# A change to a kernel

A Trainium2 kernel in raw Bass. Each change is traced through the code before it is run; then its result is given, and at the end why.

## The inputs

From the reference program:

~~~python
D_MODEL = 1024
BATCH = 1
SEQ = 256
DEPTH = 2
GRID_W = 64
N_MIXERS = 2
NA_HEADS = 16
NA_HEAD_DIM = D_MODEL // NA_HEADS
NA_KH = 8
NA_KW = 16
DA_HEADS = 8
DA_HEAD_DIM = D_MODEL // (2 * DA_HEADS)
Q_BLOCK = 128
T5_BUCKETS = 32
T5_MAX_DIST = 128
D_FF = 2816
CONV_WIDTH = 3
PLE_DIM = 256
N_NORMS = 5
N_A_LAYERS = (DEPTH + 1) // 2
N_B_LAYERS = DEPTH // 2
EPS = 1e-6
DEPTH_2 = 1
HG_HEADS = 4
HG_KDIM = 128
HG_VDIM = 128
HG_FDIM = HG_HEADS * HG_KDIM
HG_WIDTH = HG_HEADS * HG_VDIM
CHUNK = 64
MLA_HEADS = 4
Q_LORA = 256
KV_LORA = 128
NOPE_DIM = 128
ROPE_DIM = 64
V_DIM = 128
QK_DIM = NOPE_DIM + ROPE_DIM
MLA_WIDTH = MLA_HEADS * V_DIM
QBLOCK = 128
ROPE_THETA = 10000.0
MIX_WIDTH = HG_WIDTH + MLA_WIDTH
IN_SIZES = (HG_FDIM, HG_FDIM, HG_WIDTH, HG_WIDTH, Q_LORA, KV_LORA, ROPE_DIM)
IN_WIDTH = sum(IN_SIZES)
_drawn_inputs = setup_inputs
def setup_inputs(seed=0):
    out = dict(first_inputs(seed))
    for name, value in second_inputs(seed + 1).items():
        if name != "x":
            out[name + "_2"] = value
    return out
def setup_inputs(seed=0):
    import zlib
    import numpy as np
    out = dict(_drawn_inputs(seed))
    spreads = {}
    factors = {'ffn_conv_b': 3.507,
     'ln_ffn1_2': 8.0,
     'ln_mix_2': 6.291,
     'hg_out_norm_2': 26.36,
     'q_a_norm_2': 8.0,
     'kv_a_norm_2': 24.4,
     'ln_ffn2_2': 27.742,
     'ln_ple_2': 64.0,
     'ln_final_2': 8.238,
     'p_2': 3.441,
     'w_ple_gate_2': 5.162,
     'w_ple_proj_2': 3.444}
    for name, (base, spread) in spreads.items():
        noise = np.random.default_rng([zlib.crc32(name.encode()), seed]).standard_normal(out[name].shape)
        drawn = base * np.exp(spread * noise) if base else spread * noise
        out[name] = __import__('jax').numpy.asarray(drawn.astype(out[name].dtype))
    for name, factor in factors.items():
        out[name] = (out[name] * factor).astype(out[name].dtype)
    return out
~~~

## The kernel

This version passes the check below. Parts that the changes do not touch are left out, as marked.

~~~python
from contextlib import ExitStack
import math
import numpy as np
import concourse.bass as bass
from concourse import mybir
ALU = mybir.AluOpType
ACT = mybir.ActivationFunctionType
F32 = mybir.dt.float32
F32R = mybir.dt.float32r
I32 = mybir.dt.int32
AX = mybir.AxisListType
P = 128
S = 256
T = S // P
D = 1024
KT = D // P
BANK = 512
# ... lines 18 to 26 left out
WORK = 4
NA_HEADS, NA_DIM = 16, 64
# ... lines 29 to 31 left out
BUCKET_LO = [0, 1, 2, 3, 4, 5, 6, 7, 8, 12, 16, 23, 32, 46, 64, 91, S]
# ... lines 33 to 40 left out
PHASES = ["na", "ffn", "ple", "da", "ffn", "ple", "glu", "mix", "glu", "ple"]
UNSCALED = [1, 4, 6, 7, 8]
GAIN = [0, 8, 16, 24, 32, 40, 48, 56, 64, 72]
G_QA, G_SUBLN, N_VEC = 80, 83, 84
N_EARLY = 56
N_CONV = 3 * FT + FT
# ... lines 47 to 54 stand in the diff
    slabs = []
    G = {}
    H = {}
    B = {}
    count = {"g": 0, "h": 0, "used": 0, "down": 0, "acc": 0, "x": 0}
    evacuations, FREE = [0] * WORK, []
    ev = []
    E = {}
    cols = [0, 0]
    X = {}
    ACC = {}
    def stage(name, groups, steps=()):
        G[name] = count["g"]
        for i in range(groups):
            if i in steps:
                FREE.append(("split", count["h"] + max(n for n, at in enumerate(steps) if at == i) + 1))
            else:
                evacuations[count["g"] % WORK] += 1
                FREE.append(("read", evacuations[count["g"] % WORK]))
            count["g"] += 1
        count["h"] += len(steps)
        H[name] = count["h"]
# ... lines 77 to 81 left out
    def t_slab(mat, c0, g):
        add(mat[:, c0:c0 + 256].rearrange("(k p) n -> p k n", p=P), KT, 256, ("bank", g))
    def n_slab(mat, kh, c0, n, key):
        add(mat[kh * 512:(kh + 1) * 512, c0:c0 + n].rearrange("(k p) n -> p k n", p=P), 4, n, key)
    def acc_slabs(mat, ph):
        a = ACC[ph] = count["acc"]
        count["acc"] += 5 if PHASES[ph] == "ple" else 4
        if PHASES[ph] in ("na", "da", "mix"):
# ... lines 90 to 94 left out
    def norm_stage(ph, t):
        if PHASES[ph] != "ple" and ph not in UNSCALED:
            count["x"] += 2
            X[f"n{ph}.{t}"] = count["x"]
        stage(f"n{ph}.{t}", 2 if PHASES[ph] == "ple" else 0, (0, 1) * 4)
# ... lines 100 to 104 left out
    def normalized(name):
        count["x"] += 1
        X[name] = count["x"]
    for t in range(T):
        event(f"pre0.{t}", 1, None, 2, 2)
    for ph, kind in enumerate(PHASES):
        layer = ph // 3 if ph < 6 else 0
        if kind == "ple":
            stage(f"pp{ph}", 3)
        norm_stage(ph, 0)
        if ph == 0:
            stage("vec", 1)
        B[ph] = len(slabs)
        if kind in ("na", "da"):
            mat = w["na_w_qkv" if kind == "na" else "da_w_qkv"][0]
            wo = w["na_w_o" if kind == "na" else "da_w_o"][0]
            if kind == "na":
                norm_stage(ph, 1)
            for name in BANK_ORDER[ph].split():
                if name == "n1":
                    norm_stage(ph, 1)
                elif name == "taps":
                    stage("taps", 1)
                elif name[0] == "o":
                    if kind == "da":
                        for part, n in ("", DA_HEADS - 4), (".third", 2), (".last", 2):
                            event(f"o{ph}.{name[1]}{part}", n, 1.0 / 128, n)
                        for t in range(T):
# ... lines 133 to 139 stand in the diff
                if i in COLUMN_SLABS[ph]:
                    n = COLUMN_SLABS[ph].index(i)
                    t_slab(mat, n % 2 * D + 256 * (n // 2), G[f"c{ph}.{2 * n + 1}"])
                else:
                    half = 0 if i < VALUE_SLABS[ph][1] else 1
                    kh = i - VALUE_SLABS[ph][half]
                    n_slab(mat, kh, 2 * D + half * 512, 512, "used" if kh == 0 else ("bank", G[f"v{ph}.{half}.1"]))
            B[f"wo{ph}"] = len(slabs)
            acc_slabs(wo, ph)
        elif kind in ("ffn", "glu"):
            norm_stage(ph, 1)
            stage(f"up{ph}", 2 * EARLY_UP)
            if PHASES[ph + 1] == "ple":
                stage(f"pT{ph + 1}", 1, (0,))
            stage(f"late_up{ph}", 2 * (FT - EARLY_UP))
            if kind == "ffn":
                a, a0, b, b0, c = w["ffn_w_in"][layer], 0, w["ffn_w_in"][layer], F, w["ffn_w_out"][layer]
            elif ph == 6:
# ... lines 158 to 162 left out
            for j in range(STEPS):
# ... lines 164 to 166 left out
                for i in [j - 1] * (j > 0) + [j] * (j == STEPS - 1):
                    count["down"] += 2 if i < STEPS - 1 else 4
                    add(c[i * FB:(i + 1) * FB, :].rearrange("(k p) n -> p k n", p=P), 2, D,
                        ("down", count["down"]))
        elif kind == "ple":
            pr = w["ple_w_proj"][layer] if ph < 6 else w["w_ple_proj_2"][0]
            ga = w["ple_w_gate"][layer] if ph < 6 else w["w_ple_gate_2"][0]
            stage(f"last_pp{ph}", 1)
            norm_stage(ph, 1)
            add(pr.rearrange("(k p) n -> p k n", p=P), 2, D, ("bank", G[f"last_pp{ph}"]))
            acc_slabs(ga, ph)
        else:
# ... lines 179 to 184 left out
            stage("c0", 1)
# ... lines 186 to 188 left out
            stage("hf0", 1)
            stage("c1", 1)
            stage("hf1", 1)
            for c0, n, bank in ((4 * HGW, QLORA + KVLORA + ROPE, "c1"), (HGW, HGW, "hf1")):
                for kh in range(2):
                    n_slab(win, kh, c0, n, "used" if kh == 0 else ("bank", G[bank]))
            stage("m", 2, (0, 1) * 3)
            stage("hq0", 1)
            t_slab(win, 0, G["hq0"])
            stage("q", 4)
            add(w["w_q_up_2"][0].rearrange("(k p) n -> p k n", p=P), 2, MLA_HEADS * QK, ("bank", G["q"] + 3))
            stage("kn", 2)
            stage("vm", 2)
            add(w["w_kv_up_2"][0].rearrange("(k p) n -> p k n", p=P), 1, MLA_HEADS * (NOPE + VD),
                ("bank", G["vm"] + 1))
            stage("hq1", 1)
            t_slab(win, 256, G["hq1"])
            stage("qt", 4)
            stage("cum", 2)
            stage("kt", 2)
            stage("hi", 2)
            for kh in range(2):
                n_slab(win, kh, 2 * HGW, HGW, "used" if kh == 0 else ("bank", G["hi"] + 1))
            for kh in range(2):
                n_slab(win, kh, 3 * HGW, HGW, "used" if kh == 0 else ("gate", T))
            for u in range(MLA_HEADS):
                stage(f"T7.{u}", 1)
                if u == MLA_HEADS - 1:
                    stage("lev0", 2)
                stage(f"V7.{u}", 1)
            stage("omla", 2, (0, 1))
            for i in LEVEL_ORDER[1:]:
                stage(f"lev{i}", 2)
            stage("cross", 1)
            stage("ho", 2)
            stage("om", 2, (0, 1))
            B["wo7"] = len(slabs)
            acc_slabs(w["w_out_2"][0], ph)
        if kind in ("na", "da"):
# ... lines 228 to 235 left out
def two_blocks(nc, w, out):
    slabs, G, H, B, EV, E, X, ACC, FREE, n_cols = plan(w)
    n_slabs = len(slabs)
    ctx = ExitStack()
    with ctx:
# ... lines 241 to 250 left out
        xn = sb("xn", [P, T, D])
        pts7 = sb("pts7", [P, 2, BANK])
        hT_both = sb("hT_both", [P, KT, 2, S], F32R)
        hT_hi, hT_lo = hT_both[:, :, 0, :], hT_both[:, :, 1, :]
        aux_hi = sb("aux_hi", [P, 4, S], F32R)
        aux_lo = sb("aux_lo", [P, 4, S], F32R)
# ... lines 257 to 270 left out
        rinv = sb("rinv", [P, 4, 4])
# ... lines 272 to 287 left out
        qT, kT, vtok = z(0, 2048, (KT, S)), z(2048, 4096, (KT, S)), z(4096, 6144, (T, D))
        bias = z(6144, 9216, (8, 384))
        wmask = z(12504, 12568)
        rpb, sc, pts = z(7680, 9432), z(9432, 11480, (4, BANK)), z(11480, 12504, (2, BANK))
# ... lines 292 to 320 left out
        bank_free = [sem(f"bank_free{i}") for i in range(WORK)]
# ... lines 322 to 332 left out
        xn_ready, x_ready = sem("xn_ready"), sem("x_ready")
        part_hi, part_ready = sem("part_hi"), sem("part_ready")
        s_full, s_free, max_done = sem("s_full"), sem("s_free"), sem("max_done")
        exp_done, w_ready = sem("exp_done"), sem("w_ready")
# ... lines 337 to 351 left out
        def full(eng, g):
            eng.wait_ge(bank_full[g % WORK], g // WORK + 1)
        def evacuated(eng, g):
            kind, n = FREE[g]
            if kind == "split":
                eng.wait_ge(part_ready, n)
            else:
                eng.wait_ge(bank_free[g % WORK], n)
# ... lines 360 to 381 left out
        def over(ap, n):
            return bass.AP(ap.tensor, ap.offset, [*ap.ap, [0, n]])
        def backwards(ap):
            step, n = ap.ap[-1]
            return bass.AP(ap.tensor, ap.offset + step * (n - 1), [*ap.ap[:-1], [-step, n]])
        def window2(ap):
            return bass.AP(ap.tensor, ap.offset, [ap.ap[0], [P, 2], [1, S]])
        def bank(g, a=None):
            v = work[:, g % WORK, :]
            return v if a is None else v.rearrange("p (a b) -> p a b", a=a)
# ... lines 392 to 399 left out
        def split_done(eng, ph, t, k):
            eng.wait_ge(part_ready, H[f"n{ph}.{t}"] - 8 + split_order(ph).index(k) + 1)
# ... lines 402 to 413 left out
        UNITS = 8
        units_before = {0: 0, 3: UNITS, 7: 2 * UNITS}
# ... lines 416 to 434 left out
        def _(sp):
# ... lines 436 to 445 left out
            for i, (t, q) in enumerate(((0, 0), (0, 1), (1, 1))):
                half = slice(q * 512, (q + 1) * 512)
                sp.wait_ge(out_ready, i + 1)
                sp.dma_start(out[0, t * P:(t + 1) * P, half], xn[:, t, half]).then_inc(stored, 16)
            sp.wait_ge(stored, 16 * 2 * T)
        @block.gpsimd
        def _(pool):
# ... lines 453 to 523 left out
            for b in range(16):
                lo, hi = BUCKET_LO[b], BUCKET_LO[b + 1]
# ... lines 526 to 534 left out
            for ph in range(1, 10):
# ... lines 536 to 542 left out
                if ph == 7:
# ... lines 544 to 567 left out
                    pool.wait_ge(s_full, units_before[7] + MLA_HEADS)
# ... lines 569 to 584 left out
        def _(act):
# ... lines 586 to 608 left out
            def split(dst, src, scale=1.0):
                act.activation(dst, src, ACT.Copy, scale=scale).then_inc(part_hi, 1)
            def tile_parts(ph, t, steps=range(8)):
                if ph < 10:
                    for i in steps:
                        if i >= 2:
                            act.wait_ge(part_ready, H[f"n{ph}.{t}"] - 8 + i - 1)
# ... lines 616 to 722 left out
            def evac(g, dst, src, func=ACT.Copy):
                full(act, g)
                act.activation(dst, src, func).then_inc(bank_free[g % WORK], 1)
            def exps(ph, u, n, slot, maps, sc=sc):
                act.wait_ge(max_done, units_before[ph] + u + 1)
                for i in range(2 * maps):
                    tile = sc[:, slot + i // 2, (i % 2) * S:(i % 2) * S + S]
                    act.activation(tile, tile, ACT.Exp, bias=stat[:, u % 4, i:i + 1],
                                   accum_out=rsum[:, u % 4, i:i + 1]).then_inc(exp_done, 1)
            def unit_exps(ph, u):
                exps(ph, u, UNITS, 2 * (u % 2), 2)
            def weights_turned(ph, u):
                if ph == 0:
                    if 0 < u < 7:
                        full(act, G[f"V0.{u - 1}"])
                    for j in range(2):
                        dst = pts[:, j, :] if u < 7 else sc[:, j, :]
                        evac(G[f"T0.{u}"] + j, dst, bank(G[f"T0.{u}"] + j))
                else:
                    if u >= 2:
                        full(act, G[f"V{ph}.{u - 2}"])
                    g = G[f"T{ph}.{u}"]
                    evac(g, pts[:, u % 2, :], bank(g))
            def head_squares(ph, u):
                g, c = G[f"V{ph}.{u}"], E[f"o{ph}.{u // 4}"][1]
                full(act, g)
                for a in range(2):
                    col = c + 2 * (u % 4) + 1 - a
                    act.activation(bank(g)[:, S + a * P:S + (a + 1) * P], bank(g)[:, a * P:(a + 1) * P], ACT.Square,
                                   scale=rinv[:, u % 4, a:a + 1], accum_out=ssq[:, col:col + 1]).then_inc(sq_done, 1)
# ... lines 753 to 758 stand in the diff
                    for t in range(T):
                        src, ks, tile = output_half(ph, q, t, j)
                        if j == 0:
                            full(act, G[f"o{ph}.{q}"] + t)
                        else:
                            act.wait_ge(part_ready, H[f"o{ph}.{q}"] - 3 + t)
                        split(hi[:, ks, tile], src, subg[:, 0:1] if ph == 3 else 1.0)
            def columns_out(ph, n):
                g, f = G[f"c{ph}.{n}"], n // 4 * 2 + n % 2
                if n // 2 % 2 == 0:
                    evac(g, backwards(qT[:, f, :].rearrange("p (t c) -> p t c", t=T)),
# ... lines 770 to 772 left out
            def values_out(ph, half, t):
                g = G[f"v{ph}.{half}.{t}"]
                evac(g, vtok[:, t, half * 512:(half + 1) * 512], bank(g))
            def attention0():
# ... lines 777 to 781 left out
                feed(b + 5)
                unit_exps(0, 1)
                weights_turned(0, 0)
                values_out(0, 0, 0)
                values_out(0, 0, 1)
# ... lines 787 to 811 stand in the diff
                unit_exps(0, 4)
                unit_exps(0, 5)
                columns_out(0, 13)
                columns_out(0, 14)
                weights_turned(0, 4)
                feed(b + 15)
# ... lines 818 to 829 stand in the diff
                values_out(3, 0, 0)
                feed(b + 5)
                values_out(3, 0, 1)
                columns_out(3, 0)
                columns_out(3, 1)
# ... lines 835 to 864 left out
                output_parts(3, 0)
# ... lines 866 to 887 left out
                output_parts(3, 1)
# ... lines 889 to 891 left out
            def weights_turned7(u):
                if u >= 2:
                    full(act, G[f"V7.{u - 2}"])
                g = G[f"T7.{u}"]
                evac(g, pts7[:, u % 2, :].rearrange("p (a b) -> p a b", a=4), bank(g, 4))
            def ffn(ph, kind):
                b, c0, d0 = B[ph], B[f"tiles{ph}"], B[f"down{ph}"]
                feed(b + 3)
                for c in range(FT):
                    j, g = c // 2, up_bank(ph, c)
                    if c == EARLY_UP and ple_next(ph):
                        full(act, G[f"pT{ph + 1}"])
                        split(aux_hi[:, 2:4, :], bank(G[f"pT{ph + 1}"], 2))
# ... lines 905 to 908 left out
                    elif c < FT - 1:
                        feed(b + 3 * j + 5)
                    act.wait_ge(conv_done, c0 + c + 1)
# ... lines 912 to 917 left out
                    elif c == FT - 1:
# ... lines 919 to 921 left out
                    act.wait_ge(hid_done, c0 + c + 1)
                    act.activation(aux_hi[:, c % 2, :], hid32[:, c % 2, :], ACT.Copy).then_inc(hid_hi_done, 1)
# ... lines 924 to 951 left out
            def gains(src, n):
                act.dma_start(gb[:, 0:n], bass.AP(src.tensor, src.offset, [[0, P], [1, n]])).then_inc(gb_loaded, 16)
            def mixer(b):
# ... lines 955 to 965 left out
                def forget(t):
# ... lines 967 to 970 left out
                    act.activation(kin[:, t, :], bank(g), ACT.Sigmoid, scale=minus_r[:, t:t + 1])\
                        .then_inc(bank_free[g % WORK], 1)
# ... lines 973 to 990 left out
                for i in range(3):
                    for t in range(T):
                        if i == 0:
                            full(act, G["m"] + t)
                        else:
                            act.wait_ge(part_ready, H["m"] - 6 + 2 * i - 1 + t)
# ... lines 997 to 1023 left out
                for t in range(T):
                    full(act, G["hi"] + t)
                    act.activation(hv[:, t, :], bank(G["hi"] + t), ACT.Copy, scale=root(t))\
                        .then_inc(bank_free[(G["hi"] + t) % WORK], 1)
# ... lines 1028 to 1068 left out
            act.dma_start(z(11864, 12120), bass.AP(w["da_lambda"].tensor, 0, [[0, P], [1, 256]])).then_inc(lam_loaded, 16)
# ... lines 1070 to 1106 left out
            act.activation(xn[:, 1, 0:512], xn[:, 1, 0:512], ACT.Copy, scale=rstd[:, c:c + 1]).then_inc(out_half, 1)
            act.wait_ge(out_half, 1)
            act.dma_start(out[0, P:2 * P, 0:512], xn[:, 1, 0:512]).then_inc(stored, 16)
        @block.vector
        def _(dve):
# ... lines 1112 to 1135 left out
            def split(lo, src, hi, n, gain=None):
                dve.wait_ge(part_hi, n)
                if gain is None:
                    ins = dve.tensor_tensor(lo, src, hi.bitcast(F32), ALU.subtract)
                else:
                    ins = dve.scalar_tensor_tensor(out=lo, in0=src, scalar=gain, in1=hi.bitcast(F32),
                                                   op0=ALU.mult, op1=ALU.subtract)
                ins.then_inc(part_ready, 1)
# ... lines 1144 to 1149 left out
            def normed(ph, t):
                if f"n{ph}.{t}" in X:
                    i, c = E[f"pre{ph}.{t}"]
                    dve.wait_ge(rstd_done, i + 1)
                    for q in range(2):
                        half = slice(q * 512, (q + 1) * 512)
                        dve.tensor_scalar(xn[:, t, half], x[:, t, half], rstd[:, c:c + 1], None, ALU.mult)\
                            .then_inc(xn_ready, 1)
# ... lines 1158 to 1217 left out
            def scaled_columns(c0, c1):
                if c0 == 512:
                    dve.wait_ge(x_quarter, 3)
                else:
                    dve.wait_ge(x_ready, 4 * 9 + 3 + (c0 > 512))
                dve.tensor_tensor(xn[:, 1, c0:c1], x[:, 1, c0:c1], gb[:, c0:c1], ALU.mult).then_inc(out_scaled, 1)
# ... lines 1224 to 1235 left out
            def gated_end(ph):
# ... lines 1237 to 1268 left out
                if ph == 9:
                    scaled_columns(768, D)
# ... lines 1271 to 1285 left out
            def expand(u):
# ... lines 1287 to 1291 left out
                dve.tensor_tensor(dst.rearrange("p h (s c) -> p h s c", s=6),
                                  bass.AP(src.tensor, src.offset, [src.ap[0], [219, 2], [RPB_W, 6], [1, 64]]),
                                  bass.AP(wmask[:, :].tensor, wmask[:, :].offset,
                                          [wmask[:, :].ap[0], [0, 2], [0, 6], [1, 64]]), ALU.add).then_inc(table_ready, 1)
            def scores(ph, u):
                u0, base, slot = units_before[ph], score_bank(u), 2 * (u % 2)
                dve.wait_ge(s_full, u0 + u + 1)
                if u >= 2:
                    full(dve, last(ph, "T", u - 2))
                if ph == 0:
                    dve.wait_ge(table_ready, u + 1)
                for j in range(2):
                    table = bias[:, 2 * (u % 2) + j, :] if ph == 0 else bias[:, u, :]
                    ins = dve.scalar_tensor_tensor(out=sc[:, slot + j, :].rearrange("p (a b) -> p a b", a=2),
# ... lines 1306 to 1309 left out
                dve.tensor_reduce(stat[:, u % 4, 0:4], sc[:, slot:slot + 2, :].rearrange("p s (a b) -> p (s a) b", a=2),
                                  AX.X, ALU.max, negate=True).then_inc(max_done, 1)
            def weights(ph, u):
                dve.wait_ge(exp_done, exps_before(ph) + 4 * (u + 1))
                link(dve.reciprocal(rinv[:, u % 4, :], rsum[:, u % 4, :]))
                link(dve.scalar_tensor_tensor(out=coef[:, u % 4, :], in0=rinv[:, u % 4, 2:4], scalar=lamc[:, 3:4],
                                              in1=rsum[:, u % 4, 0:2], op0=ALU.mult, op1=ALU.mult))
                s = 2 * (u % 2)
                for a in range(2):
                    ins = dve.scalar_tensor_tensor(out=sc[:, s, a * S:(a + 1) * S],
# ... lines 1320 to 1335 stand in the diff
                for u in range(4 * q, 4 * q + 4):
                    evacuated(dve, G[f"V{ph}.{u}"])
                link(dve.tensor_tensor(grow[:, :, :], rstd[:, c:c + DA_HEADS].rearrange("p (h t) -> p h t", t=T),
                                       backwards(rinv[:, :, 0:2]), ALU.mult))
                for t in range(T):
                    v = xn[:, t, q * 512:(q + 1) * 512].rearrange("p (h c) -> p h c", h=4)
                    dve.tensor_tensor(v, v, over(grow[:, :, t], P), ALU.mult).then_inc(xn_ready, 1)
            def output_parts(ph, q):
                hi, lo = (aux_hi, aux_lo) if q == 0 else (hT_hi, hT_lo)
                for j in range(2):
                    for t in range(T):
                        src, ks, tile = output_half(ph, q, t, j)
                        split(lo[:, ks, tile], src, hi[:, ks, tile], H[f"o{ph}.{q}"] - 3 + 2 * j + t,
                              subg[:, 0:1] if ph == 3 else None)
            def attention0():
                b = B[0]
                feed(b + 3)
                expand(0)
                scores(0, 0)
# ... lines 1355 to 1396 stand in the diff
                feed(b + 6)
                scores(3, 0)
                scores(3, 1)
                weights(3, 0)
                feed(b + 7)
# ... lines 1402 to 1411 left out
                output_parts(3, 0)
# ... lines 1413 to 1425 left out
                output_parts(3, 1)
                feed(b + 18)
            def scores7(u):
                u0 = units_before[7]
# ... lines 1430 to 1434 left out
                dve.tensor_reduce(stat[:, u % 4, 0:2], sc7[:, u, :].rearrange("p (a b) -> p a b", a=2),
                                  AX.X, ALU.max, negate=True).then_inc(max_done, 1)
            def output7(u):
                g = G[f"V7.{u}"]
                dve.wait_ge(exp_done, exps_before(7) + 2 * (u + 1))
                link(dve.reciprocal(rinv[:, u % 4, 0:2], rsum[:, u % 4, 0:2]))
                full(dve, g)
                col = u * VD + HGW
                for a in range(2):
                    ins = dve.tensor_scalar(xn[:, 1 - a, col:col + VD], bank(g)[:, a * VD:(a + 1) * VD],
                                            rinv[:, u % 4, a:a + 1], None, ALU.mult)
                ins.then_inc(bank_free[g % WORK], 1)
# ... lines 1447 to 1459 left out
            def ffn(ph, kind):
                b, c0, d0 = B[ph], B[f"tiles{ph}"], B[f"down{ph}"]
                layer = ph // 3
                def hidden_lo(c):
                    dve.wait_ge(hid_hi_done, c0 + c + 1)
                    dve.tensor_tensor(aux_lo[:, c % 2, :], hid32[:, c % 2, :], aux_hi[:, c % 2, :].bitcast(F32),
                                      ALU.subtract).then_inc(hid_ready, 1)
                for c in range(FT):
                    g, j = up_bank(ph, c), c // 2
                    if c == EARLY_UP and ple_next(ph):
                        split(aux_lo[:, 2:4, :], bank(G[f"pT{ph + 1}"], 2), aux_hi[:, 2:4, :], H[f"pT{ph + 1}"])
                    full(dve, g)
                    src, hid = gsum[:, c % 2, :], hid32[:, c % 2, :]
                    dve.tensor_reduce(src, bank(g).rearrange("p (e s) -> p s e", e=2), AX.X, ALU.add)\
                        .then_inc(bank_free[g % WORK], 1)
                    evacuated(dve, g)
# ... lines 1476 to 1491 left out
                    if c >= 2:
# ... lines 1493 to 1495 left out
                        dve.wait_ge(hid_hi_done, c0 + c - 1)
                    full(dve, g + 1)
                    dve.tensor_reduce(hid, bank(g + 1).rearrange("p (e s) -> p s e", e=2), AX.X, ALU.add)\
                        .then_inc(bank_free[(g + 1) % WORK], 1)
                    evacuated(dve, g + 1)
                    dve.wait_ge(act_done, c0 + c + 1)
# ... lines 1502 to 1544 left out
            def mixer(b):
                def latents(t):
# ... lines 1547 to 1552 left out
                    dve.tensor_scalar(cn[:, t, QLORA:384], bank(g)[:, QLORA:384], rstd[:, c:c + 1], rstd[:, r:r + 1],
                                      ALU.mult, ALU.mult)\
                        .then_inc(bank_free[g % WORK], 1)
# ... lines 1556 to 1586 left out
                def gather(i):
                    for q in range(2):
# ... lines 1589 to 1593 left out
                        dve.copy_predicated(A[:, 4 * q:4 * q + 4, :], bass.AP(m.tensor, m.offset, [m.ap[0], [0, 4], [1, P]]),
                                            bank(g, 4)).then_inc(bank_free[g % WORK], 1)
                def query(i):
# ... lines 1597 to 1599 left out
                    dve.tensor_tensor(hq[:, 2 * i:2 * i + 2, :], bank(g, 2),
                                      bass.AP(rb7.tensor, rb7.offset, [rb7.ap[0], [0, 2], [1, S]]), ALU.mult)\
                        .then_inc(bank_free[g % WORK], 1)
# ... lines 1603 to 1659 left out
                d3, o3 = [v.rearrange("p (h t) -> p h t", h=4) for v in (dec[1], qk[7])]
                dve.tensor_tensor(o3[:, :, P:S], hq[:, :, P:S], d3[:, :, P:S], ALU.mult)
                dve.tensor_tensor(o3[:, :, 0:P], hk[:, :, 0:P], d3[:, :, 0:P], ALU.mult).then_inc(qk_ready, 1)
# ... lines 1663 to 1666 left out
                def gated(t):
# ... lines 1668 to 1670 left out
                    dve.tensor_tensor(v.rearrange("p (h c) -> p h c", h=4), bank(g, 4),
                                      over(rstd[:, c:c + 4], P), ALU.mult).then_inc(bank_free[g % WORK], 1)
                    evacuated(dve, g)
                    link(dve.tensor_tensor(v, v, gb[:, 0:HGW], ALU.mult))
                    dve.tensor_tensor(v, v, gate[:, t, :], ALU.mult).then_inc(xn_ready, 1)
# ... lines 1676 to 1682 left out
            dve.tensor_copy(vecT[:, 0:KT], bank(g)[:, 0:KT]).then_inc(bank_free[g % WORK], 1)
            normed(0, 0)
            evacuated(dve, g)
            def lambdas():
                dve.wait_ge(lam_loaded, 16)
                link(dve.tensor_tensor(lamp, lamr[:, :, 0, :], lamr[:, :, 1, :], ALU.mult))
                dve.tensor_reduce(lamc[:, 0:2], lamp, AX.X, ALU.add).then_inc(lam_sum, 1)
            def rotary():
# ... lines 1691 to 1702 left out
                c1 = 6.28125
                c2 = float(np.round((2 * math.pi - c1) * 2 ** 21) / 2 ** 21)
                c3 = 2 * math.pi - c1 - c2
# ... lines 1706 to 1718 left out
            def taps_out():
# ... lines 1720 to 1726 left out
                dve.tensor_copy(vecT[:, KT:N_EARLY], bank(g)[:, 2 * N_CONV + N_VEC - N_EARLY + KT:2 * N_CONV + N_VEC])\
                    .then_inc(bank_free[g % WORK], 1)
# ... lines 1729 to 1749 left out
            dve.tensor_scalar(xn[:, 1, 512:D], xn[:, 1, 512:D], rstd[:, c:c + 1], None, ALU.mult).then_inc(out_ready, 1)
        @block.tensor
        def _(pe):
# ... lines 1753 to 1764 left out
            def cols(i, n=P):
                return slice(i * n, (i + 1) * n)
# ... lines 1767 to 1779 left out
            def turn_x(ph, t):
# ... lines 1781 to 1791 left out
                for q in range(2):
# ... lines 1793 to 1798 left out
                    else:
                        pe.wait_ge(xn_ready, X[f"n{ph}.{t}"] - 1 + q)
# ... lines 1801 to 1828 left out
            def rows(g, n, width):
                for kh in range(2):
                    v = slab(n + kh)
                    for t in range(T):
# ... lines 1833 to 1838 left out
                        elif t == 1:
                            ins.then_inc(used, 1)
            def value_rows(ph, half, kh, t):
# ... lines 1842 to 1850 left out
                elif t == 1:
# ... lines 1852 to 1858 left out
            def gate_pieces(ph, n):
                for t in range(T):
                    for i in range(4 if t == 0 else 2):
# ... lines 1862 to 1870 left out
                        elif t == 1:
# ... lines 1872 to 1876 left out
                for j in range(2):
# ... lines 1878 to 1881 left out
                    for kh in range(2):
# ... lines 1883 to 1888 left out
                        elif j == 1:
# ... lines 1890 to 1897 left out
            def first_columns():
                v = w_hi[:, 0, :].rearrange("p (k n) -> p k n", k=KT)
                pe.wait_ge(hi_done, 1)
                for c in range(2):
                    b = open_bank(pe, G[f"c0.{c}"])
                    for k in BLOCKS:
                        if c == 0:
                            split_done(pe, 0, 1, k)
                        for part in (hT_hi, hT_lo):
                            pe.matmul(b[:, 0:S], v[:, k, cols(c)], part[:, k, :], start=k == 0 and part is hT_hi, stop=False)
                v = slab(0)[1]
                for c in range(2):
                    g = G[f"c0.{c}"]
                    for k in range(KT):
                        ins = pe.matmul(work[:, g % WORK, 0:S], v[:, k, cols(c)], hT_hi[:, k, :],
                                        start=False, stop=k == KT - 1)
                    ins.then_inc(bank_full[g % WORK], 1)
            def unit_scores(ph, u):
                for i in range(2):
                    evacuated(pe, G[f"c{ph}.{4 * (u // 2) + 2 * i + u % 2}"])
                if u >= 2:
                    pe.wait_ge(s_free, units_before[ph] + u - 1)
                for a in range(2):
                    for j in range(2):
                        p = slice(j * 64, j * 64 + 64)
                        ins = pe.matmul(acc[:, score_bank(u) + j, cols(a, S)], qT[p, u, cols(1 - a)], kT[p, u, :],
                                        start=True, stop=True)
                ins.then_inc(s_full, 1)
# ... lines 1926 to 1956 stand in the diff
                    pe.wait_ge(s_free, units_before[ph] + UNITS - 1 + t)
# ... lines 1958 to 1964 stand in the diff
                if ks[-1] < 3:
                    return
                if kh == 1:
                    ins.then_inc(acc_full, 1)
                elif t == 1:
                    ins.then_inc(used, 1)
            def attention0():
# ... lines 1972 to 1995 left out
                value_rows(0, 1, 1, 1)
                unit_values(0, 2)
                unit_turn(0, 3)
                half_columns(0, 8)
# ... lines 2000 to 2006 stand in the diff
                unit_scores(0, 5)
                half_columns(0, 13)
                half_columns(0, 14)
                unit_turn(0, 4)
# ... lines 2011 to 2016 left out
                unit_values(0, 5)
                unit_turn(0, 6)
                output_piece(0, 0, 0, 1)
                unit_turn(0, 7)
# ... lines 2021 to 2027 stand in the diff
                output_piece(0, 1, 1, 0)
                output_piece(0, 1, 1, 1, range(2))
                turn_x(1, 0)
                output_piece(0, 1, 1, 1, range(2, 4))
            def attention3():
# ... lines 2033 to 2064 left out
                output_turn(3, 0)
# ... lines 2066 to 2087 left out
                output_turn(3, 1)
# ... lines 2089 to 2094 left out
            def ffn(ph):
                b0, c0 = B[ph], B[f"tiles{ph}"]
# ... lines 2097 to 2108 left out
                def second_tile(c):
                    v = [slab(b0 + i) for i in range(2)]
                    d = [work[:, (up_bank(ph, c) + i) % WORK, :] for i in range(2)]
                    for n, (k, i) in enumerate(FIRST_UP if c == 0 else [(k, i) for i in range(2) for k in range(KT)]):
# ... lines 2113 to 2119 left out
                            ins = pe.matmul(d[i][:, 0:S], v[i][1][:, k, cols(c)], hT_hi[:, k, :],
# ... lines 2121 to 2134 left out
                def down(c, ts=range(T)):
                    v = slab(b0 + min(3 * (c // 2) + 4, 3 * STEPS - 1))
                    pe.wait_ge(hid_ready, c0 + c + 1)
# ... lines 2138 to 2162 left out
                if ple_next(ph):
                    pe.wait_ge(part_ready, H[f"pT{ph + 1}"])
# ... lines 2165 to 2174 left out
            def mixer(b):
# ... lines 2176 to 2191 left out
                    tile_rows(G["hi"] + t, b + 8, HGW, t, kh)
                def gate_piece(t, kh):
                    v = slab(b + 10 + kh)
                    if kh == 0:
                        pe.wait_ge(s_free, units_before[7] + t + 1)
# ... lines 2197 to 2214 left out
                def weights(u):
                    pe.wait_ge(exp_done, exps_before(7) + 2 * (u + 1))
# ... lines 2217 to 2239 left out
                def late_piece(t, half):
                    if t == 0 and half == 0:
                        pe.wait_ge(part_ready, H["omla"])
                        pe.wait_ge(gate_read, T)
                        pe.wait_ge(s_free, units_before[7] + MLA_HEADS)
# ... lines 2245 to 2264 left out
                pe.wait_ge(part_ready, H["m"])
# ... lines 2266 to 2346 left out
                o3 = qk[7].rearrange("p (h t) -> p h t", h=4)
# ... lines 2348 to 2363 left out
                pe.wait_ge(xn_ready, X["hg.0"])
                turn(G["om"], [xn[:, 0, cols(i)] for i in range(4)])
                late_piece(1, 1)
                pe.wait_ge(xn_ready, X["hg.1"])
                turn(G["om"] + 1, [xn[:, 1, cols(i)] for i in range(4)])
                for t in range(T):
                    pe.wait_ge(part_ready, H["om"] - 1 + t)
# ... lines 2371 to 2415 left out
~~~

## The check

Each version is built for the chip and then run in the instruction-level simulator with its race detector on. The run must end, and the outputs must be finite and agree with the reference within bounds. A version can fail by a data race, a semaphore race, a deadlock, NaN or inf, wrong values, a read of memory that it has not written, or a refusal by the build. The simulator fills memory that was never written with NaN and refuses most reads of bytes that still belong to an earlier tile.

## Change 1, to the kernel above

~~~diff
--- before.py
+++ after.py
@@ -47,8 +47,8 @@
 EARLY_UP = FT - 4
 COLUMN_SLABS = {0: [0, 1, 4, 5, 8, 9, 10, 11], 3: [2, 3, 4, 5, 8, 9, 10, 11]}
 VALUE_SLABS = {0: [2, 6], 3: [0, 6]}
-BANK_ORDER = {0: "c0 c1 c2 c3 taps v0.0 v0.1 T0 c4 V0 T1 c5 V1 c6 c7 v1.0 v1.1 T2 V2 T3 c8 V3 c9 c10 o0 c11 c12 c13"
-                 " c14 T4 c15 V4 T5 V5 T6 T7 V6 V7 o1",
+BANK_ORDER = {0: "c0 c1 c2 c3 taps v0.0 v0.1 T0 c4 V0 T1 c5 V1 c6 c7 v1.0 v1.1 T2 V2 T3 c8 V3 c9 c10 c11 c12 c13"
+                 " c14 T4 c15 V4 T5 V5 T6 T7 V6 V7",
               3: "v0.0 n1 v0.1 c0 c1 c2 c3 c4 c5 c6 T0 c7 V0 T1 v1.0 V1 v1.1 T2 V2 T3 c8 V3 c9 c10 o0 c11 c12 c13"
                  " c14 T4 c15 V4 T5 V5 T6 T7 V6 V7 o1"}
 def plan(w):
@@ -133,7 +133,8 @@
                             normalized(f"o{ph}.{name[1]}.{t}")
                     stage(f"o{ph}.{name[1]}", 2, (0, 1) * 2)
                 elif name[0] in "cTV":
-                    stage(f"{name[0]}{ph}.{name[1:]}", 2 if name[0] == "T" and kind == "na" else 1)
+                    stage(f"{name[0]}{ph}.{name[1:]}", 2 if name[0] == "T" and kind == "na" else 1,
+                          (0,) if name[0] == "V" and kind == "na" else ())
                 else:
                     stage(f"v{ph}.{name[1:]}", 1)
             for i in range(12):
@@ -753,6 +754,10 @@
                 o = xn[:, 1, u * P:(u + 1) * P]
                 act.activation(bass.AP(o.tensor, o.offset, [o.ap[0], [-D, 2], [1, P]]), bank(g)[:, 0:S]
                                .rearrange("p (a b) -> p a b", a=2), ACT.Copy).then_inc(bank_free[g % WORK], 1)
+            def turned_output(u):
+                g = G[f"V0.{u}"]
+                full(act, g)
+                split((aux_hi if u < 4 else hT_hi)[:, u, :], backwards(bank(g)[:, 0:S]))
             def output_parts(ph, q):
                 hi = aux_hi if q == 0 else hT_hi
                 for j in range(2):
@@ -787,25 +792,28 @@
                 feed(b + 7)
                 columns_out(0, 4)
                 weights_turned(0, 1)
+                turned_output(0)
                 feed(b + 8)
                 columns_out(0, 5)
                 feed(b + 9)
                 columns_out(0, 6)
                 feed(b + 10)
                 columns_out(0, 7)
+                turned_output(1)
                 unit_exps(0, 2)
                 unit_exps(0, 3)
                 values_out(0, 1, 0)
                 weights_turned(0, 2)
                 values_out(0, 1, 1)
                 weights_turned(0, 3)
+                turned_output(2)
                 feed(b + 11)
                 columns_out(0, 8)
                 feed(b + 12)
                 columns_out(0, 9)
+                turned_output(3)
                 feed(b + 13)
                 columns_out(0, 10)
-                output_parts(0, 0)
                 columns_out(0, 11)
                 feed(b + 14)
                 columns_out(0, 12)
@@ -818,12 +826,15 @@
                 columns_out(0, 15)
                 feed(b + 16)
                 weights_turned(0, 5)
+                turned_output(4)
                 unit_exps(0, 6)
                 unit_exps(0, 7)
                 weights_turned(0, 6)
+                turned_output(5)
                 feed(b + 17)
                 weights_turned(0, 7)
-                output_parts(0, 1)
+                turned_output(6)
+                turned_output(7)
                 feed(b + 19)
             def attention3():
                 b = B[3]
@@ -1320,16 +1331,15 @@
                                                    in0=sc[:, s + 1, a * S:(a + 1) * S], scalar=coef[:, u % 4, a:a + 1],
                                                    in1=sc[:, s, a * S:(a + 1) * S], op0=ALU.mult, op1=ALU.add)
                 ins.then_inc(w_ready, 1)
-            def output(u):
-                g = G[f"V0.{u}"]
+            def normalised(u):
+                slot = 2 * (u % 2)
                 dve.wait_ge(exp_done, 4 * (u + 1))
                 link(dve.reciprocal(rinv[:, u % 4, :], rsum[:, u % 4, :]))
-                full(dve, g)
-                o, v, r = xn[:, 1, u * P:(u + 1) * P], bank(g), rinv[:, u % 4, :]
-                dve.tensor_tensor(bass.AP(o.tensor, o.offset, [o.ap[0], [-D, 2], [64, 2], [1, 64]]),
-                                  bass.AP(v.tensor, v.offset, [v.ap[0], [64, 2], [P, 2], [1, 64]]),
-                                  bass.AP(r.tensor, r.offset, [r.ap[0], [1, 2], [2, 2], [0, 64]]), ALU.mult)\
-                    .then_inc(bank_free[g % WORK], 1)
+                v = sc[:, slot:slot + 2, :].rearrange("p s (a b) -> p (s a) b", a=2)
+                dve.tensor_tensor(v, v, over(rinv[:, u % 4, :], S), ALU.mult).then_inc(w_ready, 1)
+            def turned_output(u):
+                hi, lo = (aux_hi, aux_lo) if u < 4 else (hT_hi, hT_lo)
+                split(lo[:, u, :], backwards(bank(G[f"V0.{u}"])[:, 0:S]), hi[:, u, :], H[f"V0.{u}"])
             def scaled_outputs(ph, q):
                 i, c = E[f"o{ph}.{q}"]
                 dve.wait_ge(rstd_done, i + 3)
@@ -1355,42 +1365,48 @@
                 expand(1)
                 taps_out()
                 feed(b + 4)
+                normalised(0)
                 scores(0, 1)
                 expand(2)
                 feed(b + 5)
+                normalised(1)
                 expand(3)
                 feed(b + 6)
                 feed(b + 7)
-                output(0)
-                output(1)
+                turned_output(0)
+                turned_output(1)
                 feed(b + 8)
                 feed(b + 9)
                 scores(0, 2)
                 expand(4)
                 scores(0, 3)
+                normalised(2)
                 feed(b + 10)
+                normalised(3)
                 expand(5)
-                output(2)
-                output(3)
+                turned_output(2)
                 feed(b + 11)
+                turned_output(3)
                 feed(b + 12)
-                output_parts(0, 0)
                 scores(0, 4)
                 expand(6)
                 scores(0, 5)
+                normalised(4)
                 feed(b + 13)
+                normalised(5)
                 expand(7)
                 feed(b + 14)
                 feed(b + 15)
                 scores(0, 6)
-                output(4)
+                turned_output(4)
                 scores(0, 7)
+                normalised(6)
                 feed(b + 16)
-                output(5)
+                turned_output(5)
+                normalised(7)
                 feed(b + 17)
-                output(6)
-                output(7)
-                output_parts(0, 1)
+                turned_output(6)
+                turned_output(7)
                 feed(b + 19)
             def attention3():
                 b = B[3]
@@ -1926,31 +1942,29 @@
             def unit_turn(ph, u):
                 e0, slot, g = exps_before(ph), 2 * (u % 2), G[f"T{ph}.{u}"]
                 for j in range(2 if ph == 0 else 1):
-                    if ph == 0:
-                        pe.wait_ge(exp_done, e0 + 4 * u + 2 * (j + 1))
-                    else:
-                        pe.wait_ge(w_ready, u + 1)
+                    pe.wait_ge(w_ready, units_before[ph] + u + 1)
                     turn(g + j, [sc[:, slot + j, a * S + k * P:a * S + (k + 1) * P] for k in range(T) for a in range(2)])
             def unit_values(ph, u):
                 g = G[f"V{ph}.{u}"]
                 b = open_bank(pe, g)
                 for j in range(2 if ph == 0 else 1):
                     evacuated(pe, G[f"T{ph}.{u}"] + j)
-                    if ph == 0:
-                        wt, n, c0 = (pts if u < 7 else sc)[:, j, :], NA_DIM, (2 * u + j) * NA_DIM
-                    else:
-                        wt, n, c0 = pts[:, u % 2, :], P, u * P
+                if ph == 0:
+                    wt = pts if u < 7 else sc
+                    for k in range(T):
+                        for j in range(2):
+                            c0 = (2 * u + j) * NA_DIM
+                            ins = pe.matmul(b[j * NA_DIM:(j + 1) * NA_DIM, 0:S], vtok[:, k, c0:c0 + NA_DIM],
+                                            wt[:, j, cols(k, S)], start=k == 0, stop=k == 1)
+                else:
                     for a in range(2):
                         for k in range(T):
-                            ins = pe.matmul(b[:, (2 * j + a) * n:(2 * j + a + 1) * n], wt[:, cols(2 * k + a)],
-                                            vtok[:, k, c0:c0 + n], start=k == 0, stop=k == 1)
+                            ins = pe.matmul(b[:, cols(a)], pts[:, u % 2, cols(2 * k + a)], vtok[:, k, cols(u)],
+                                            start=k == 0, stop=k == 1)
                 ins.then_inc(bank_full[g % WORK], 1)
             def output_turn(ph, q):
-                if ph == 0:
-                    evacuated(pe, G[f"V0.{4 * q + 3}"])
                 for t in range(T):
-                    if ph == 3:
-                        pe.wait_ge(xn_ready, X[f"o3.{q}.{t}"])
+                    pe.wait_ge(xn_ready, X[f"o3.{q}.{t}"])
                     turn(G[f"o{ph}.{q}"] + t, [xn[:, t, cols(4 * q + i)] for i in range(4)])
             def output_piece(ph, kh, t, half, ks=range(4)):
                 if kh == 0 and half == 0 and ks[0] == 0:
@@ -1958,7 +1972,9 @@
                 v = slab(B[f"wo{ph}"] + 2 * kh + half)
                 src, k0 = (aux, 0) if kh == 0 else (hT, 4)
                 for k in ks:
-                    if half == 0 and k % 2 == 0:
+                    if half == 0 and ph == 0:
+                        pe.wait_ge(part_ready, H[f"V0.{4 * kh + k}"])
+                    elif half == 0 and k % 2 == 0:
                         pe.wait_ge(part_ready, H[f"o{ph}.{kh}"] - 3 + k + t)
                     ins = product3(acc[:, 2 * t + half, :], both(src, every, k0 + k, cols(t)), both(v, every, k, every),
                                    kh == 0 and k == 0, kh == 1 and k == 3)
@@ -2000,7 +2016,6 @@
                 unit_values(0, 3)
                 half_columns(0, 9)
                 half_columns(0, 10)
-                output_turn(0, 0)
                 half_columns(0, 11)
                 unit_scores(0, 4)
                 half_columns(0, 12)
@@ -2021,7 +2036,6 @@
                 unit_values(0, 6)
                 unit_values(0, 7)
                 output_piece(0, 0, 1, 0)
-                output_turn(0, 1)
                 output_piece(0, 0, 1, 1)
                 output_piece(0, 1, 0, 0)
                 output_piece(0, 1, 0, 1)
~~~

### Trace

1. Hunks in order.
 - BANK_ORDER[0]: o0 and o1 removed, which moves later bank numbers.
 - plan: each phase-0 V stage gets one split step; touches FREE, H, part_hi, part_ready.
 - ACT: new `turned_output(u)`, reading bank V0.u and writing aux_hi or hT_hi.
 - ACT `attention0`: eight turned_output calls replace two output_parts calls.
 - DVE: `output` becomes `normalised` (sc, rinv, w_ready) plus `turned_output` (aux_lo or hT_lo, part_ready).
 - DVE `attention0`: the call order changes.
 - PE: unit_turn waits w_ready; unit_values writes two 64-partition blocks; output_turn keeps only its phase-3 wait; output_piece waits H[V0.*]; the phase-0 output_turn calls go.

2. Split numbering. `stage` with steps (0,) appends ("split", count["h"]+1), leaves `evacuations` alone and adds 1 to h. With h0 = H["n0.1"], V0.0 is h0+1 and V0.7 is h0+8. Formerly o0 and o1 took 4 each, so the total is still 8 and phase 1 starts at the same value. ACT calls turned_output 0 to 7 in ascending order, and so does DVE. Each ACT call increments part_hi once; each DVE call waits H and increments part_ready once. Neither increments bank_free, which fits FREE having no "read" entry. The counts agree.

3. w_ready. Phase 0 now adds 8, one per normalised(u). unit_turn waits `units_before[ph] + u + 1`: 1 to 8 in phase 0, 9 to 16 in phase 3, where `weights` increments once per unit. No other printed line waits on w_ready. This closes in the printed code.

4. normalised data. ACT's exp i fills sc[slot + i//2] at (i%2)*256 and rsum column i. The DVE view `p s (a b) -> p (s a) b` has rows 2s+a, so row i meets rinv[:, u%4, i], broadcast by [0, 256]. Reciprocal and multiply are joined by `link`. exp_done at 4(u+1) covers all four exps. Is sc overwritten before the transposes read it? scores(u+2) waits full on the last T bank of u, which PE opens after w_ready u+1. For u=7, ACT puts weights in sc[0:2], unit 6's slot; PE finished T6 before T7 became full, because matmuls complete in program order. This closes.

5. Value matmuls. For unit 0: lhsT = vtok[:, k, 0:64] then 64:128, rhs = wt[:, j, 256k:256k+256], output partitions 0–63 and 64–127, columns 0–255. The turn list runs k outer, a inner, so blocks 2k and 2k+1 are key tile k with a=0 and 1; cols(k, 256) is right. K=128, M=64, N=256 fits one bank. The Trainium skill's TensorE page makes the output's start partition the column tile, with 64 allowed. Two start flags share a bank: order (k0,j0), (k0,j1), (k1,j0), (k1,j1). The skill's PSUM page gives the zero region as bank times written quadrants, so j=1's start clears quadrants 2–3 only and j=0 keeps its sum in 0–1. The single increment on the last matmul suffices by program order of completion.

6. Orientation. unit_scores takes queries of tile 1-a, and columns_out stores queries through `backwards` within each tile. Column 128a+c is token (1-a)*128 + 127-c = 255-(128a+c). Reading `backwards(bank(g)[:, 0:S])` yields tokens 0 to 255. Feature row j*64+d of unit u is feature 128u+64j+d, hence aux or hT slice u, matching output_piece's k0+k. ACT and DVE both read the reversed PSUM source; DVE has one PSUM input, the other being SBUF hi.

7. Overwriting hT. turned_output(4) writes hT_hi[:, 4, :], while columns still read all eight slices. V4 is stage 35 and c15 is 34 (counting c0 as 0), so V4 full follows c15 if PE issues in this order; the issue lines are left out. aux is written earlier than before, from V0; no printed line reads it before that in phase 0, though preamble lines are left out.

8. Banks. Numbers: T0 7–8, V0 10, T1 11–12, V1 14, v1.1 18, T2 19–20, V2 21, T3 22–23, V3 25, c12 29, T4 32–33, V4 35, T5 36–37, V5 38, T6 39–40, T7 41–42, V6 43, V7 44. Reuse is four later.
 - V1 needs V0's split: ACT does it after weights_turned(1), DVE after feed(b+7); neither needs V1.
 - v1.1 needs V1's split: ACT does it before exps 2, and PE reaches V1 earlier.
 - V3 needs V2's split, after T3 is evacuated; T3 needs w_ready 4 from normalised(3), which DVE reaches before turned_output(2).
 - c12 needs V3's split, which needs only c9.
 - T6 needs V4's split: ACT does it before exps 6, DVE after scores 6.
 - T7's second bank needs V5's split: ACT does it after weights_turned(6), DVE after normalised(6).
 - Bank 43 needs T6.
 No cycle appears.

9. Can DVE stall while ACT runs ahead on slabs? DVE's turned_output(1) follows feed(b+7); ACT's follows feed(b+10) and columns_out(7). So ACT must run three slabs ahead. The old output(1) waited only V1 full. PE's c5, c6 and c7 use slabs b+4 and b+5 by COLUMN_SLABS, already split on both engines. What remains is whether ACT's feed(b+10) needs DVE's lo of b+8 or b+9; the feed body and ring depth are left out. Key placement offers a clue: ACT feeds b+10 after c5, the release of slab b+4, which fits a ring of about six. Nothing printed makes it fail. A second lag, normalised(4) after feed(b+12) while ACT's exps 4 follow feed(b+14), is two slabs.

10. Other PE orders. normalised(2) follows scores(3), so unit_scores(3) must precede unit_turn(2); those lines are left out. normalised(4) follows scores(5), and PE prints unit_scores(0,5) before unit_turn(0,4). normalised(6) follows scores(7); unit_scores(0,7) is not among the lines from unit_values(0,5) to unit_turn(0,7), so it must precede unit_turn(6) as T7 depends on it.

11. output_piece, phase 0. Each half-0 piece waits H[V0.4kh+k] before each k. Half 1 of the same t and kh follows half 0 in the printed calls for t=1 and for kh=1. The waits dropped with output_turn guarded xn, which phase 0's attention output no longer uses; turn_x(1,0) keeps its own waits.

12. Weighing. The riskiest new access is the two interleaved 64-partition groups in one bank, closed by the per-quadrant zero region and by start partition 64. The riskiest new order is DVE waiting at feed(b+7) for ACT past feed(b+10), open only through the unseen ring. Counts, layouts and bank reuse agree, so the forecast is a pass, with deadlock as the main remaining risk.

Verdict before the run: it passes the check (chance of passing: 75 in 100).

### Result

The version passed the check. It also gave the right result on a Trainium2 chip.

## Why change 1 passed

A near version deadlocked:

~~~text
DeadlockException: Deadlock detected!
simulate(): machine quiescent with 57 timeline(s) still parked — deadlock:
  core 0 I-1042: parked on SemWait { wait: SyncWait { sync_type: semaphore, id: 150, ant_name: Some("max_done"), wait_mode: sem_ge_imm, wait_value: Some(3), wait_reg: None }, receive_overhead_ns: 8 }
  core 0 I-3065: parked on SemWait { wait: SyncWait { sync_type: semaphore, id: 146, ant_name: Some("part_hi"), wait_mode: sem_ge_imm, wait_value: Some(18), wait_reg: None }, receive_overhead_ns: 7 }
[cut]
~~~

From that version to this one:

~~~diff
--- before.py
+++ after.py
@@ -800,9 +800,9 @@
                 feed(b + 10)
                 columns_out(0, 7)
+                turned_output(1)
                 unit_exps(0, 2)
                 unit_exps(0, 3)
                 values_out(0, 1, 0)
                 weights_turned(0, 2)
-                turned_output(1)
                 values_out(0, 1, 1)
                 weights_turned(0, 3)
~~~

The easiest place to break is the split of V0.1. DVE's printed order is `turned_output(0)`, `turned_output(1)`, the feeds of b+8 and b+9, then `scores(0, 2)`. DVE's `turned_output(1)` opens with `dve.wait_ge(part_hi, n)`, n being H["V0.1"]: 8 + 8 normalisation steps, then V0.0 and V0.1, so 18. ACT's `unit_exps(0, 2)` opens with a wait for `max_done` at 0 + 2 + 1 = 3, which only `scores(0, 2)` supplies.

ACT therefore has to issue its own `turned_output(1)` before `unit_exps(0, 2)`, and this version does, directly after `columns_out(0, 7)`. ACT's half needs only bank V0.1 full; part_hi then reaches 18, DVE passes on to the scores, and max_done reaches 3.

The near version put the call after `weights_turned(0, 2)`. Its message shows both sides parked: I-1042 on max_done 3 (likely ACT in `unit_exps(0, 2)`) and I-3065 on part_hi 18 (likely DVE in `turned_output(1)`). Each waited on an instruction behind the other's. The rule comes from the code, with the message confirming both values: a split is a handshake, so its ACT half may not stand behind an ACT wait that DVE satisfies only after its own half.

The trace in hindsight. The forecast was right. Step 8 came nearest to deciding it, noting that ACT splits V1 "before exps 2", but it tied this only to bank v1.1 and missed the max_done edge back to DVE's scores.

Step 8 is false in "which needs only c9": ACT's `turned_output(3)` also follows `feed(b + 12)`, DVE's follows `feed(b + 11)`. Step 9 is loose in "ACT feeds b+10 after c5": the call directly before it is `columns_out(0, 6)`. Step 9 is false in "waited only V1 full": the removed `output(u)` first waited for `exp_done` at 4(u + 1). Step 12's "open only through the unseen ring" leaves out a condition: the max_done wait closes no cycle here only because ACT's `turned_output(1)` stands before `unit_exps(0, 2)`.

Step 9's ring of "about six" was a guess, and steps 7 and 10 rested on left-out PE lines; the pass settles that these orders run.

To carry over. When a two-engine split is moved among softmax stages, list both engines' orders and check that the half which signals first precedes every wait on its engine that the other engine satisfies only after its own half.
